# A change to a kernel

A Trainium2 kernel in Tile. Each change is traced through the code before it is run; then its result is given, and at the end why.

## The inputs

From the reference program:

~~~python
D_MODEL = 1024
BATCH = 1
SEQ = 1024
DEPTH = 2
CTX_LEN = 256
GRID_W = 64
HEAD_DIM = 64
AXIS_DIM = HEAD_DIM // 2
ATTN_WIDTH = D_MODEL // 2
N_Q_HEADS = ATTN_WIDTH // HEAD_DIM
N_KV_HEADS = N_Q_HEADS // 4
KV_WIDTH = N_KV_HEADS * HEAD_DIM
FOURIER_WIDTH = D_MODEL // 4
FOURIER_GROUP = 64
N_FOURIER_GROUPS = FOURIER_WIDTH // FOURIER_GROUP
GMLP_WIDTH = D_MODEL // 4
GMLP_HEAD = 64
N_GMLP_HEADS = GMLP_WIDTH // GMLP_HEAD
CHUNK = 128
Q_BLOCK = 128
MIX_WIDTH = ATTN_WIDTH + FOURIER_WIDTH + GMLP_WIDTH
IN_WIDTH = ATTN_WIDTH + 2 * KV_WIDTH + FOURIER_WIDTH + 2 * GMLP_WIDTH
SPLITS = [ATTN_WIDTH, ATTN_WIDTH + KV_WIDTH, ATTN_WIDTH + 2 * KV_WIDTH,
          ATTN_WIDTH + 2 * KV_WIDTH + FOURIER_WIDTH,
          ATTN_WIDTH + 2 * KV_WIDTH + FOURIER_WIDTH + GMLP_WIDTH]
D_FF = 4 * D_MODEL
ROPE_THETA = 10000.0
EPS = 1e-6
kernel_name = 'hybrid_fourier_gmlp_gqa_prefix_dit'
_drawn_inputs = setup_inputs
def setup_inputs(seed: int = 0) -> dict:
    key = jax.random.key(seed)
    ks = jax.random.split(key, 17)
    f32 = jnp.float32
    n = lambda k, s: jax.random.normal(k, s, dtype=f32)
    return {
        'x': n(ks[0], (BATCH, SEQ, D_MODEL)),
        'c': n(ks[1], (BATCH, D_MODEL)),
        'ctx': n(ks[2], (BATCH, CTX_LEN, D_MODEL)),
        'c_ctx': n(ks[3], (D_MODEL,)),
        'w_ada': n(ks[4], (DEPTH, D_MODEL, 6 * D_MODEL)) * (0.5 * D_MODEL ** -0.5),
        'b_ada': n(ks[5], (DEPTH, 6 * D_MODEL)) * 0.01,
        'norm1_g': 1.0 + 0.02 * n(ks[6], (DEPTH, D_MODEL)),
        'norm2_g': 1.0 + 0.02 * n(ks[7], (DEPTH, D_MODEL)),
        'w_in': n(ks[8], (DEPTH, D_MODEL, IN_WIDTH)) * D_MODEL ** -0.5,
        'q_norm_g': 1.0 + 0.02 * n(ks[9], (DEPTH, HEAD_DIM)),
        'k_norm_g': 1.0 + 0.02 * n(ks[10], (DEPTH, HEAD_DIM)),
        'gmlp_v_g': 1.0 + 0.02 * n(ks[11], (DEPTH, GMLP_WIDTH)),
        'w_spatial': n(ks[12], (DEPTH, N_GMLP_HEADS, CHUNK, CHUNK)) * CHUNK ** -0.5,
        'b_spatial': n(ks[13], (DEPTH, N_GMLP_HEADS, CHUNK)) * 0.02,
        'w_out': n(ks[14], (DEPTH, MIX_WIDTH, D_MODEL)) * MIX_WIDTH ** -0.5,
        'w_mlp1': n(ks[15], (DEPTH, D_MODEL, D_FF)) * D_MODEL ** -0.5,
        'w_mlp2': n(ks[16], (DEPTH, D_FF, D_MODEL)) * D_FF ** -0.5,
    }
def setup_inputs(seed=0):
    import zlib
    import numpy as np
    out = dict(_drawn_inputs(seed))
    spreads = {}
    factors = {'ctx': 8.0,
     'c_ctx': 2.922,
     'b_ada': 2.698,
     'norm1_g': 8.0,
     'norm2_g': 4.478,
     'q_norm_g': 8.0,
     'k_norm_g': 8.0,
     'gmlp_v_g': 8.0,
     'b_spatial': 8.0}
    for name, (base, spread) in spreads.items():
        noise = np.random.default_rng([zlib.crc32(name.encode()), seed]).standard_normal(out[name].shape)
        drawn = base * np.exp(spread * noise) if base else spread * noise
        out[name] = __import__('jax').numpy.asarray(drawn.astype(out[name].dtype))
    for name, factor in factors.items():
        out[name] = (out[name] * factor).astype(out[name].dtype)
    return out
~~~

## The kernel

This version passes the check below.

~~~python
from contextlib import ExitStack
import numpy as np
import concourse.bass as bass
import concourse.tile as tile
from concourse import mybir
from concourse._compat import with_exitstack
from concourse.masks import make_identity
from concourse.tile_scheduler import get_on_chip_tiles_written_by_instruction
F32 = mybir.dt.float32
F32R = mybir.dt.float32r
BF16 = mybir.dt.bfloat16
AF = mybir.ActivationFunctionType
ALU = mybir.AluOpType
AX = mybir.AxisListType
P = 128
D = 1024
KC = D // P
SEQ = 1024
CTX = 256
NT = SEQ // P
NCT = CTX // P
DFF = 4096
NFF = DFF // P
HD = 64
NH = 8
EPS = 1e-6
LATE = 2
DEPTH = 2
QUADS = [(0, 1, 2, 3), (4, 5, 6, 7), (8, 9)]
QOF = {t: (qi, i) for qi, q in enumerate(QUADS) for i, t in enumerate(q)}
def _constants():
    n = np.arange(SEQ)
    inv = np.float32(10000.0) ** (-np.arange(0, 32, 2, dtype=np.float32) / np.float32(32))
    inv = inv.astype(np.float32)
    row = (n // 64).astype(np.float32)[:, None] * inv
    col = (n % 64).astype(np.float32)[:, None] * inv
    row = row.astype(np.float32)
    col = col.astype(np.float32)
    rope = np.zeros((2, SEQ, HD), np.float32)
    for a, ang in enumerate((row, col)):
        c = np.cos(ang.astype(np.float64))
        s = np.sin(ang.astype(np.float64))
        rope[0, :, a * 32:a * 32 + 16] = c
        rope[0, :, a * 32 + 16:a * 32 + 32] = c
        rope[1, :, a * 32:a * 32 + 16] = -s
        rope[1, :, a * 32 + 16:a * 32 + 32] = s
    m = np.arange(256)[:, None]
    a = np.arange(256)[None, :]
    dft = np.zeros((256, 7 * 256), np.float64)
    for i, b in enumerate((0, 2, 1)):
        ph = 2 * np.pi * ((m * (4 * a + b)) % 1024) / 1024.0
        dft[:, i * 512:i * 512 + 256] = np.cos(ph) / 32
        dft[:, i * 512 + 256:i * 512 + 512] = -np.sin(ph) / 32
    dft[:, 1536:1792] = -dft[:, 1024:1280]
    d = np.arange(P)
    ph = 2 * np.pi * ((d[:, None] * d[None, :]) % 64) / 64.0
    same = (d[:, None] // 64) == (d[None, :] // 64)
    ch = np.concatenate([np.where(same, np.cos(ph), 0.0), np.where(same, np.sin(ph), 0.0),
                         np.where(same, -np.sin(ph), 0.0)], axis=1) / 8
    return {"rope": rope, "dft": dft.astype(np.float32), "chd": ch.astype(np.float32)}
def allocate_in_order(tc, first, tag_of):
    seen, last = set(), {}
    for ins in tc.nc.cur_bb.bb.instructions[first:]:
        for t in get_on_chip_tiles_written_by_instruction(ins):
            tag = tag_of.get(t.name.rsplit("_", 1)[0])
            if tag is None or t.name in seen:
                continue
            seen.add(t.name)
            prev = last.get(tag)
            if prev is not None and prev is not ins:
                tc.add_manual_dep(ins, prev.name,
                                  mybir.DependencyInfo(mybir.DependencyClass.NoSync, mybir.DependencyReason.DATA),
                                  reason="slot order")
            last[tag] = ins
@with_exitstack
def hybrid_block_kernel(ctx: ExitStack, tc: tile.TileContext, a: dict, out: bass.AP):
    nc = tc.nc
    sb = ctx.enter_context(tc.tile_pool(name="sb", bufs=1))
    ps = ctx.enter_context(tc.tile_pool(name="ps", bufs=1, space=bass.MemoryType.PSUM))
    dr = ctx.enter_context(tc.tile_pool(name="dr", bufs=1, space=bass.MemoryType.DRAM))
    BUFS = {"S": 40, "L": 12, "T": 8, "M": 4, "R": 3, "W1": 8, "W2": 8, "pB": 6}
    cnt = [0]
    tag_of = {}
    first_ins = len(nc.cur_bb.bb.instructions)
    def alloc(tag, shape, dt):
        cnt[0] += 1
        tag_of[f"{tag}_{cnt[0]}"] = tag
        return sb.tile([P] + list(shape), dt, tag=tag, bufs=BUFS[tag], name=f"{tag}_{cnt[0]}")
    def S(*shape, dt=F32):
        return alloc("S", shape, dt)
    def L(*shape, dt=F32):
        return alloc("L", shape, dt)
    def T(*shape, dt=F32R):
        return alloc("T", shape, dt)
    def M(*shape, dt=F32):
        return alloc("M", shape, dt)
    def R(*shape):
        return alloc("R", shape, F32)
    def small(tag, shape, bufs, dt=F32):
        cnt[0] += 1
        tag_of[f"{tag}_{cnt[0]}"] = tag
        return sb.tile([P] + list(shape), dt, tag=tag, bufs=bufs, name=f"{tag}_{cnt[0]}")
    def PA(*shape, dt=F32):
        cnt[0] += 1
        tag_of[f"pA_{cnt[0]}"] = "A"
        return ps.tile([P] + list(shape), dt, tag="A", bufs=2, name=f"pA_{cnt[0]}")
    def PB(*shape, dt=F32):
        cnt[0] += 1
        tag_of[f"pB_{cnt[0]}"] = "B"
        return ps.tile([P] + list(shape), dt, tag="B", bufs=4, name=f"pB_{cnt[0]}")
    def DR(name, *shape):
        return dr.tile(list(shape), F32, tag=name, name=name)
    V, A, E, G = nc.vector, nc.scalar, nc.tensor, nc.gpsimd
    def load(dst, src):
        nc.sync.dma_start(dst, src)
    def store(dst, src):
        nc.sync.dma_start(dst, src)
    def pair(mk, w):
        if 2 * w <= 512:
            t = mk(2, w, dt=F32R)
            return t[:, 0], t[:, 1]
        return mk(w, dt=F32R), mk(w, dt=F32R)
    def bc(ap, shape):
        return ap.to_broadcast(shape)
    ident = small("ident", [P], 1)
    make_identity(nc, ident)
    identr = small("identr", [P], 1, F32R)
    V.tensor_copy(identr, ident)
    mask = small("mask", [4], 1)
    G.memset(mask, 0.0)
    G.memset(mask[:, 0:1], 1.0)
    G.memset(mask[:, 3:4], 1.0)
    cc = M(P)
    load(cc[0:8, :], a["c"].rearrange("o (k p) -> (o k) p", p=P))
    load(cc[8:16, :], a["c_ctx"].rearrange("(k p) -> k p", p=P))
    cps = PB(512)
    E.transpose(cps[:, 0:16], cc[0:16, :], ident[0:16, 0:16])
    sil = small("sil", [16], 1)
    A.activation(sil, cps[:, 0:16], AF.Silu)
    def mm3(o, lh, ll, rh, rl, first, last):
        E.matmul(o, lh, rh, start=first, stop=False)
        E.matmul(o, lh, rl, start=False, stop=False)
        E.matmul(o, ll, rh, start=False, stop=last)
    gates = {}
    mods = {}
    def mod_rows(l, blk, prow, nj):
        bias = M(512)
        src = a["b_ada"][l:l + 1, blk * 512:(blk + 1) * 512]
        load(bias[0:nj, :], bc(src, [nj, 512]))
        rows = M(512)
        V.tensor_add(rows[0:nj, :], prow[0:nj, :], bias[0:nj, :])
        grp, half = blk // 2, blk % 2
        if grp in (2, 5):
            for j in range(nj):
                g = DR(f"gate_{l}_{grp}_{half}_{j}", 1, 512)
                store(g, rows[j:j + 1, :])
                gates[l, grp, half, j] = g
        else:
            tp = PB(4, 2)
            for i in range(4):
                E.transpose(tp[:, i, 0:nj], rows[0:nj, i * P:(i + 1) * P], ident[0:nj, 0:nj])
            if (l, grp) not in mods:
                mods[l, grp] = small(f"mod{grp}", [2, KC], 2)
            mt = mods[l, grp]
            gsl = slice(half * 4, half * 4 + 4)
            for j in range(nj):
                if grp in (1, 4):
                    gn = gn1[l] if grp == 1 else gn2[l]
                    V.scalar_tensor_tensor(mt[:, j, gsl], tp[:, :, j], 1.0, gn[:, gsl], ALU.add, ALU.mult)
                else:
                    V.tensor_copy(mt[:, j, gsl], tp[:, :, j])
    gn1, gn2 = {}, {}
    for nm, dct in (("norm1_g", gn1), ("norm2_g", gn2)):
        raw = M(P)
        load(raw[0:16, :], a[nm].rearrange("l (k p) -> (l k) p", p=P))
        tp = PB(512)
        E.transpose(tp[:, 0:16], raw[0:16, :], ident[0:16, 0:16])
        t = small(nm, [16], 1)
        V.tensor_copy(t, tp[:, 0:16])
        for l in range(DEPTH):
            dct[l] = t[:, l * 8:(l + 1) * 8]
    def ada_on_pe(l, groups):
        pr = {g: PA(2, 512) if False else [PB(512), PB(512)] for g in groups}
        for k in range(KC):
            for g in groups:
                w = L(D)
                load(w, a["w_ada"][l, k * P:(k + 1) * P, g * D:(g + 1) * D])
                for half in range(2):
                    E.matmul(pr[g][half][0:2, :], sil[:, k:16:8], w[:, half * 512:(half + 1) * 512],
                             start=(k == 0), stop=(k == KC - 1))
        for g in groups:
            for half in range(2):
                mod_rows(l, 2 * g + half, pr[g][half], 2)
    def ada_block(l, blk, nj):
        acc = [M(512) for _ in range(nj)]
        for k2 in range(KC // 2):
            w = L(2, 512)
            load(w, a["w_ada"][l, 2 * k2 * P:(2 * k2 + 2) * P, blk * 512:(blk + 1) * 512]
                 .rearrange("(k p) n -> p k n", p=P))
            for kk in range(2):
                k = 2 * k2 + kk
                for j in range(nj):
                    s = sil[:, j * 8 + k:j * 8 + k + 1]
                    if k == 0:
                        V.tensor_scalar_mul(acc[j], w[:, kk, :], s)
                    else:
                        V.scalar_tensor_tensor(acc[j], w[:, kk, :], s, acc[j], ALU.mult, ALU.add)
            yield
        pr = PB(512)
        for j in range(nj):
            E.matmul(pr[0:nj, :], mask[:, 2 * j:2 * j + nj], acc[j], start=(j == 0), stop=(j == nj - 1))
        mod_rows(l, blk, pr, nj)
        yield
    bg = []
    def pump(n=1):
        while n and bg:
            try:
                next(bg[0])
                n -= 1
            except StopIteration:
                bg.pop(0)
    def finish_bg():
        while bg:
            pump()
    def rstd_chain(dst, ssq, n, inv_n):
        v = small("rv", [16], 4)
        r = small("rr", [16], 4)
        t = small("rt", [16], 4)
        V.tensor_scalar(v[:, :n], ssq, inv_n, EPS, ALU.mult, ALU.add)
        A.activation(r[:, :n], v[:, :n], AF.Sqrt)
        V.reciprocal(r[:, :n], r[:, :n])
        V.tensor_mul(t[:, :n], r[:, :n], r[:, :n])
        V.scalar_tensor_tensor(t[:, :n], v[:, :n], -0.5, t[:, :n], ALU.mult, ALU.mult)
        V.scalar_tensor_tensor(dst, t[:, :n], 1.5, r[:, :n], ALU.add, ALU.mult)
    def norm_quad(xt, am, bm, j):
        n = len(xt)
        ssq = small("ssq", [4], 3)
        for i, x in enumerate(xt):
            junk = M(D, dt=BF16)
            A.activation(junk, x, AF.Square, accum_out=ssq[:, i:i + 1])
        rs = small("rs", [4], 3)
        rstd_chain(rs[:, :n], ssq[:, :n], n, 1.0 / D)
        for i, x in enumerate(xt):
            V.tensor_scalar_mul(x, x, rs[:, i:i + 1])
        yh, yl = [], []
        for k2 in range(KC // 2):
            tp = PA(2, 512)
            for kk in range(2):
                k = 2 * k2 + kk
                for i, x in enumerate(xt):
                    E.transpose(tp[:, kk, i * P:(i + 1) * P], x[:, k * P:(k + 1) * P], ident)
                y = M(512)
                w = n * P
                A.activation(y[:, :w], tp[:, kk, :w], AF.Identity, bias=bm[:, j, k:k + 1], scale=am[:, j, k:k + 1])
                h, lo = pair(S, w)
                A.copy(h, y[:, :w])
                V.tensor_sub(lo, y[:, :w], h)
                yh.append(h)
                yl.append(lo)
        return yh, yl
    def split_cols(src, l_ap, c0, w):
        wh, wl = [], []
        for k2 in range(KC // 2):
            raw = R(2, w)
            load(raw, l_ap[2 * k2 * P:(2 * k2 + 2) * P, c0:c0 + w].rearrange("(k p) n -> p k n", p=P))
            for kk in range(2):
                h = alloc("W1", [w], F32R)
                A.copy(h, raw[:, kk, :])
                lo = alloc("W2", [w], F32R)
                V.tensor_sub(lo, raw[:, kk, :], h)
                wh.append(h)
                wl.append(lo)
        return wh, wl
    def rms_heads(t3, sq3, nh, ssq):
        A.activation(sq3, t3, AF.Square)
        V.reduce_sum(ssq, sq3, axis=AX.X)
    def xsrc(l, t):
        if l == 0:
            if t < NT:
                return a["x"][0, t * P:(t + 1) * P, :]
            return a["ctx"][0, (t - NT) * P:(t - NT + 1) * P, :]
        return xout[l - 1, t]
    xout, xmid = {}, {}
    state = {}
    def layer(l):
        last = l == DEPTH - 1
        tiles = list(range(NT)) if last else list(range(NT + NCT))
        quads = [q for q in QUADS if q[0] in tiles]
        am1, bm1 = mods[l, 1], mods[l, 0]
        grow = small("grow", [4, HD], 1)
        for i, nm in enumerate(("q_norm_g", "k_norm_g")):
            load(grow[:, i, :], bc(a[nm][l:l + 1, :], [P, HD]))
            gs = a[nm][l:l + 1, :].rearrange("o (x h d) -> o x h d", x=2, h=2)
            for hh in range(2):
                load(grow[:, 2 + i, :].rearrange("p (x h d) -> p x h d", x=2, h=2)[:, :, hh, :],
                     bc(gs[:, :, 1 - hh, :], [P, 2, 16]))
        rope = []
        for i in range(2):
            rt = L(2, NT, HD)
            for cs in range(2):
                load(rt[:, cs, :, :], a["rope"][cs].rearrange("(t p) d -> p t d", p=P))
            for cs in range(2):
                V.tensor_mul(rt[:, cs], rt[:, cs], bc(grow[:, 2 * cs + i, :].unsqueeze(1), [P, NT, HD]))
            rope.append(rt)
        vg = small("vg", [256], 1)
        load(vg, bc(a["gmlp_v_g"][l:l + 1, :], [P, 256]))
        yq = {}
        for qi, q in enumerate(QUADS):
            if l == 0:
                xt = []
                for t in q:
                    x = L(D)
                    load(x, xsrc(l, t))
                    xt.append(x)
            else:
                xt = state.pop(("x", qi))
            yq[qi] = norm_quad(xt, am1, bm1, 0 if qi < 2 else 1)
        def proj(o, t, wh, wl, w):
            qi, i = QOF[t]
            yh, yl = yq[qi]
            tok = slice(i * P, (i + 1) * P)
            for k in range(KC):
                mm3(o[:, :w], yh[k][:, tok], yl[k][:, tok], wh[k][:, :w], wl[k][:, :w], k == 0, k == KC - 1)
        win = a["w_in"][l]
        def rope_apply(dst, src, nh, t, which):
            rt = rope[which]
            V.tensor_mul(dst, src, bc(rt[:, 0, t, :].unsqueeze(1), [P, nh, HD]))
            m2 = T(512, dt=F32)
            m2v = m2[:, 0:nh * HD].rearrange("p (g h d) -> p g h d", h=2, d=16)
            sv = src.rearrange("p n (x h d) -> p n x h d", x=2, h=2)
            sn = rt[:, 1, t, :].rearrange("p (x h d) -> p x h d", x=2, h=2)
            m5 = m2[:, 0:nh * HD].rearrange("p (n x h d) -> p n x h d", n=nh, x=2, h=2)
            for hh in range(2):
                for x in range(2):
                    V.tensor_mul(m5[:, :, x, hh, :], sv[:, :, x, 1 - hh, :],
                                 bc(sn[:, x, hh, :].unsqueeze(1), [P, nh, 16]))
            V.tensor_add(dst, dst, m2[:, 0:nh * HD].rearrange("p (n d) -> p n d", d=HD))
        kvf = {}
        wh, wl = split_cols(None, win, 512, 512)
        for t in range(NT + NCT):
            need_f = t in tiles
            w = 512 if need_f else 256
            o = PB(512)
            proj(o, t, wh, wl, w)
            st = T(512, dt=F32)
            A.copy(st[:, 128:w], o[:, 128:w])
            sq = T(512, dt=F32)
            kv3 = st[:, 0:128].rearrange("p (n d) -> p n d", d=HD)
            ok = o[:, 0:128].rearrange("p (n d) -> p n d", d=HD)
            ssq = small("kssq", [2], 3)
            rms_heads(ok, sq[:, 0:128].rearrange("p (n d) -> p n d", d=HD), 2, ssq)
            rs = small("krs", [2], 3)
            rstd_chain(rs, ssq, 2, 1.0 / HD)
            if t < NT:
                rope_apply(kv3, ok, 2, t, 1)
            else:
                V.tensor_mul(kv3, ok, bc(grow[:, 1, :].unsqueeze(1), [P, 2, HD]))
            V.tensor_mul(kv3, kv3, bc(rs.unsqueeze(2), [P, 2, HD]))
            d = DR(f"kvf_{l}_{t}", P, 512)
            store(d[:, 0:w], st[:, 0:w])
            kvf[t] = d
            if l == 0:
                pump(1)
        qd = {}
        wh, wl = split_cols(None, win, 0, 512)
        for t in tiles:
            o = PB(512)
            proj(o, t, wh, wl, 512)
            st = T(512, dt=F32)
            sq = T(512, dt=F32)
            s3 = st.rearrange("p (n d) -> p n d", d=HD)
            o3 = o.rearrange("p (n d) -> p n d", d=HD)
            ssq = small("qssq", [8], 3)
            rms_heads(o3, sq.rearrange("p (n d) -> p n d", d=HD), 8, ssq)
            rs = small("qrs", [8], 3)
            rstd_chain(rs, ssq, 8, 1.0 / HD)
            if t < NT:
                rope_apply(s3, o3, 8, t, 0)
            else:
                V.tensor_mul(s3, o3, bc(grow[:, 0, :].unsqueeze(1), [P, 8, HD]))
            V.tensor_mul(s3, s3, bc(rs.unsqueeze(2), [P, 8, HD]))
            d = DR(f"q_{l}_{t}", P, 512)
            store(d, st)
            qd[t] = d
            if l == 0:
                pump(1)
        wsr = R(4, P)
        load(wsr, a["w_spatial"][l].rearrange("h p q -> p h q"))
        wtp = PB(4, P)
        for h in range(4):
            E.transpose(wtp[:, h, :], wsr[:, h, :], ident)
        ws2 = L(2, 4, P, dt=F32R)
        wsh, wsl = ws2[:, 0], ws2[:, 1]
        A.copy(wsh, wtp)
        V.tensor_sub(wsl, wtp, wsh)
        bsp = small("bsp", [4], 1)
        bsr = M(P)
        load(bsr[0:4, :], a["b_spatial"][l])
        btp = PB(512)
        E.transpose(btp[:, 0:4], bsr[0:4, :], ident[0:4, 0:4])
        V.tensor_copy(bsp, btp[:, 0:4])
        mixd = {}
        wh, wl = split_cols(None, win, 1024, 512)
        def gmlp_quad(qi):
            q = QUADS[qi]
            n = len(q)
            gu = L(4, 256)
            vh = [S(4, 2, HD, dt=F32R) for _ in range(2)]
            vl = [S(4, 2, HD, dt=F32R) for _ in range(2)]
            for i, t in enumerate(q):
                o = PB(512)
                proj(o, t, wh, wl, 512)
                A.activation(gu[:, i, :], o[:, 0:256], AF.Gelu_apprx_tanh)
                gv = T(512, dt=F32)
                A.activation(gv[:, 0:256], o[:, 256:512], AF.Gelu_apprx_tanh)
                g3 = gv[:, 0:256].rearrange("p (n d) -> p n d", d=HD)
                s3 = gv[:, 256:512].rearrange("p (n d) -> p n d", d=HD)
                ssq = small("gssq", [4], 3)
                rms_heads(g3, s3, 4, ssq)
                rs = small("grs", [4], 3)
                rstd_chain(rs, ssq, 4, 1.0 / HD)
                V.tensor_mul(g3, g3, bc(rs.unsqueeze(2), [P, 4, HD]))
                V.tensor_mul(gv[:, 0:256], gv[:, 0:256], vg)
                for j in range(2):
                    A.copy(vh[j][:, i], g3[:, 2 * j:2 * j + 2, :])
                    V.tensor_sub(vl[j][:, i], g3[:, 2 * j:2 * j + 2, :], vh[j][:, i])
            for j in range(2):
                o = PB(2, 4, HD)
                for hh in range(2):
                    h = 2 * j + hh
                    mm3(o[:, hh, 0:n, :], wsh[:, h, :], wsl[:, h, :], vh[j][:, 0:n, hh, :], vl[j][:, 0:n, hh, :],
                        True, True)
                for hh in range(2):
                    h = 2 * j + hh
                    u = gu[:, 0:n, h * HD:(h + 1) * HD]
                    V.scalar_tensor_tensor(u, o[:, hh, 0:n, :], bsp[:, h:h + 1], u, ALU.add, ALU.mult)
            for j in range(2):
                tp = PB(512)
                for i in range(n):
                    E.transpose(tp[:, i * P:(i + 1) * P], gu[:, i, j * P:(j + 1) * P], ident)
                m = T(512, dt=F32)
                A.copy(m[:, :n * P], tp[:, :n * P])
                d = DR(f"mixg_{l}_{qi}_{j}", P, 512)
                store(d[:, :n * P], m[:, :n * P])
                mixd[qi, 6 + j] = d
        def fourier():
            def tables(*wanted):
                th, tl = {}, {}
                for nm, c0 in wanted:
                    for mt in range(2):
                        raw = R(512)
                        load(raw, a["dft"][mt * P:(mt + 1) * P, c0:c0 + 512])
                        h = alloc("W1", [512], F32R)
                        A.copy(h, raw)
                        lo = alloc("W2", [512], F32R)
                        V.tensor_sub(lo, raw, h)
                        th[nm, mt], tl[nm, mt] = h, lo
                return th, tl
            def zsplit(src):
                h = S(2, 256, dt=F32R)
                A.copy(h, src)
                lo = S(2, 256, dt=F32R)
                V.tensor_sub(lo, src, h)
                return h, lo
            def pos_dft(terms, ch):
                o = PB(512)
                n = len(terms) * 2
                i = 0
                for (zh, zl), nm in terms:
                    for mt in range(2):
                        c = slice(ch * P, (ch + 1) * P)
                        mm3(o, zh[:, mt, c], zl[:, mt, c], th[nm, mt], tl[nm, mt], i == 0, i == n - 1)
                        i += 1
                h = S(512, dt=F32R)
                A.copy(h, o)
                lo = S(512, dt=F32R)
                V.tensor_sub(lo, o, h)
                return h, lo
            def ch_dft(o, f, neg):
                fh, fl = f
                mm3(o, chh[:, 0:P], chl[:, 0:P], fh[:, 0:256], fl[:, 0:256], True, False)
                s = 2 if neg else 1
                mm3(o, chh[:, s * P:(s + 1) * P], chl[:, s * P:(s + 1) * P], fh[:, 256:512], fl[:, 256:512],
                    False, True)
            th, tl = tables((0, 0), (2, 512))
            chr_ = R(512)
            load(chr_[:, 0:384], a["chd"])
            chh = S(512, dt=F32R)
            A.copy(chh[:, 0:384], chr_[:, 0:384])
            chl = S(512, dt=F32R)
            V.tensor_sub(chl[:, 0:384], chr_[:, 0:384], chh[:, 0:384])
            yield
            fj = []
            for j in range(4):
                f = S(2, 256)
                for i in range(2):
                    load(f[:, i, :], kvf[2 * j + i][:, 256:512])
                fj.append(f)
            s02, s13 = S(2, 256), S(2, 256)
            V.tensor_add(s02, fj[0], fj[2])
            V.tensor_add(s13, fj[1], fj[3])
            yield
            V.tensor_sub(fj[0], fj[0], fj[2])
            V.tensor_sub(fj[1], fj[1], fj[3])
            yield
            V.tensor_add(fj[2], s02, s13)
            V.tensor_sub(fj[3], s02, s13)
            yield
            z = []
            for f in fj:
                z.append(zsplit(f))
                yield
            d02, d13, z0, z2 = z
            fts = [[T(512, dt=F32) for _ in range(2)] for _ in range(2)]
            for ch in range(2):
                ft = fts[ch]
                f0 = pos_dft([(z0, 0)], ch)
                yield
                f2 = pos_dft([(z2, 2)], ch)
                yield
                o = PB(2, 256)
                ch_dft(o[:, 0, :], f0, False)
                ch_dft(o[:, 1, :], f2, False)
                for i in range(2):
                    for j in range(2):
                        A.copy(ft[i][:, 2 * j::4], o[:, j, i * P:(i + 1) * P])
                yield
            if not last:
                fc = S(2, 256)
                for i in range(2):
                    load(fc[:, i, :], kvf[NT + i][:, 256:512])
                A.mul(fc, fc, 2.0)
                zc = zsplit(fc)
                for ch in range(2):
                    f = pos_dft([(zc, 0)], ch)
                    yield
                    o = PB(512)
                    ch_dft(o[:, 0:256], f, False)
                    m = T(512, dt=F32)
                    A.copy(m[:, 0:256], o[:, 0:256])
                    d = DR(f"mixf_{l}_2_{ch}", P, 512)
                    store(d[:, 0:256], m[:, 0:256])
                    mixd[2, 4 + ch] = d
                    yield
            th, tl = tables((1, 1024), (3, 1280))
            yield
            for ch in range(2):
                ft = fts[ch]
                f1 = pos_dft([(d02, 1), (d13, 3)], ch)
                yield
                o = PB(2, 256)
                ch_dft(o[:, 0, :], f1, False)
                ch_dft(o[:, 1, :], f1, True)
                for i in range(2):
                    A.copy(ft[i][:, 1::4], o[:, 0, i * P:(i + 1) * P])
                    hi = 255 - i * P
                    stop = hi - P
                    A.copy(ft[i][:, 3::4], o[:, 1, hi:(stop if stop >= 0 else None):-1])
                    d = DR(f"mixf_{l}_{i}_{ch}", P, 512)
                    store(d, ft[i])
                    mixd[i, 4 + ch] = d
                yield
        kh, kl, vs = {}, {}, {}
        def keys_values(qi):
            q = QUADS[qi]
            n = len(q)
            kv = L(4, 256)
            for i, t in enumerate(q):
                load(kv[:, i, :], kvf[t][:, 0:256])
            w = n * P
            for h in range(2):
                kk = kv[:, 0:n, h * HD:(h + 1) * HD].unsqueeze(2)
                kth, ktl = pair(S, w)
                th_, tl_ = (x.rearrange("p (n b d) -> p n b d", b=2, d=HD) for x in (kth, ktl))
                A.copy(th_, bc(kk, [P, n, 2, HD]))
                V.tensor_sub(tl_, bc(kk, [P, n, 2, HD]), th_)
                dh, dl = pair(S, w)
                for src, dst, dct in ((kth, dh, kh), (ktl, dl, kl)):
                    tp = PB(512, dt=F32R)
                    for i in range(n):
                        E.transpose(tp[:, i * P:(i + 1) * P], src[:, i * P:(i + 1) * P], identr)
                    A.copy(dst, tp[:, 0:w])
                    dct[h, qi] = dst
            vv = L(4, 2, 2, HD, dt=F32R)
            v4 = kv[:, 0:n, 128:256].rearrange("p n (h d) -> p n h d", h=2)
            A.copy(vv[:, 0:n, :, 0, :], v4)
            V.tensor_sub(vv[:, 0:n, :, 1, :], v4, vv[:, 0:n, :, 0, :])
            vs[qi] = vv
        mixa = {}
        def prepare(qi, hp):
            q = QUADS[qi]
            n = len(q)
            qt = S(n, 2, HD)
            for i, t in enumerate(q):
                load(qt[:, i].rearrange("p a b -> p (a b)"), qd[t][:, hp * P:(hp + 1) * P])
            res = []
            qss = pair(S, n * P)
            qTs = pair(S, n * P)
            for hh in range(2):
                qs = qss[hh].rearrange("p (n b d) -> p n b d", b=2, d=HD)
                A.copy(qs[:, :, 0, :], qt[:, :, hh, :])
                V.tensor_sub(qs[:, :, 1, :], qt[:, :, hh, :], qs[:, :, 0, :])
                tp = PB(512, dt=F32R)
                for i in range(n):
                    E.transpose(tp[:, i * P:(i + 1) * P], qss[hh][:, i * P:(i + 1) * P], identr)
                A.copy(qTs[hh], tp[:, 0:n * P])
                res.append(qTs[hh].rearrange("p (n q) -> p n q", n=n))
            return res
        def flat(ap):
            return ap.rearrange("p a b -> p (a b)")
        def scores(u, b):
            kvh = u["hp"] // 2
            big = u["big"]
            sB = PB(512)
            sA = PA(2, 512) if big else None
            for k in u["keys"]:
                w = len(QUADS[k]) * P
                o = sA[:, k, :] if k < 2 else sB[:, 0:w]
                E.matmul(o, u["qT"][:, b, :], kh[kvh, k], start=True, stop=False)
                E.matmul(o, u["qT"][0:HD, b, :], kl[kvh, k][0:HD, :], start=False, stop=True)
            mx = small("mx", [3], 4)
            V.reduce_max(mx[:, 0:1], sB[:, 0:256], axis=AX.X)
            if big:
                V.reduce_max(mx[:, 1:2], flat(sA), axis=AX.X)
                V.tensor_scalar(mx[:, 2:3], mx[:, 0:1], mx[:, 1:2], -0.125, ALU.max, ALU.mult)
            else:
                V.tensor_scalar_mul(mx[:, 2:3], mx[:, 0:1], -0.125)
            p2 = alloc("pB", [256], F32)
            A.activation(p2, sB[:, 0:256], AF.Exp, bias=mx[:, 2:3], scale=0.125, accum_out=u["den"][:, b, 0:1])
            u["pb"].append(p2)
            if big:
                p1 = L(D)
                A.activation(p1, flat(sA), AF.Exp, bias=mx[:, 2:3], scale=0.125, accum_out=u["den"][:, b, 1:2])
                u["pa"].append(p1)
        def weigh(u, ci):
            n = len(QUADS[u["qi"]])
            w = n * P
            k, i = u["chunks"][ci]
            tp = PB(512)
            for b in range(n):
                src = u["pa"][b][:, (k * 4 + i) * P:(k * 4 + i + 1) * P] if k < 2 else u["pb"][b][:, i * P:(i + 1) * P]
                E.transpose(tp[:, b * P:(b + 1) * P], src, ident)
            ph = T(512)
            A.copy(ph[:, :w], tp[:, :w])
            pl = T(512)
            V.tensor_sub(pl[:, :w], tp[:, :w], ph[:, :w])
            return ph, pl
        def values(u, ci, ph, pl):
            n = len(QUADS[u["qi"]])
            w = n * P
            k, i = u["chunks"][ci]
            if ci == 0:
                u["o"] = PB(512)
            o = u["o"]
            vv = flat(vs[k][:, i, u["hp"] // 2])
            end = ci == len(u["chunks"]) - 1
            if not end:
                E.matmul(o[:, :w], vv, ph[:, :w], start=(ci == 0), stop=False)
            E.matmul(o[0:HD, :w], vv[:, 0:HD], pl[:, :w], start=False, stop=False)
            if end:
                E.matmul(o[:, :w], vv, ph[:, :w], start=False, stop=True)
        def gather(u):
            n = len(QUADS[u["qi"]])
            w = n * P
            hh, pr = u["hh"], u["pair"]
            if hh == 0:
                pr["rd"] = small("rd", [4, 2], 2)
                pr["un"] = M(512)
            rd, den, o = pr["rd"], u["den"], u["o"]
            if u["big"]:
                V.tensor_add(rd[:, 0:n, hh], den[:, 0:n, 0], den[:, 0:n, 1])
                V.reciprocal(rd[:, 0:n, hh], rd[:, 0:n, hh])
            else:
                V.reciprocal(rd[:, 0:n, hh], den[:, 0:n, 0])
            t = M(512)
            A.copy(t[0:HD, :w], o[HD:P, :w])
            V.tensor_add(pr["un"][hh * HD:(hh + 1) * HD, :w], o[0:HD, :w], t[0:HD, :w])
            if hh == 1:
                rw = M(4, 2, HD)
                V.tensor_copy(rw[:, 0:n], bc(rd[:, 0:n].unsqueeze(3), [P, n, 2, HD]))
                rb = PB(512)
                for b in range(n):
                    E.matmul(rb[:, b * P:(b + 1) * P], flat(rw[:, b]), ident, start=True, stop=True)
                m = S(512)
                V.tensor_mul(m[:, :w], pr["un"][:, :w], rb[:, :w])
                mixa[u["qi"], u["hp"]] = m
        def unit(qi, head, pairs):
            keys = (2,) if qi == 2 else (2, 0, 1)
            return {"qi": qi, "hp": head // 2, "hh": head % 2, "keys": keys, "big": qi < 2,
                    "pair": pairs.setdefault((qi, head // 2), {}), "pa": [], "pb": [],
                    "chunks": [(k, i) for k in keys for i in range(len(QUADS[k]))]}
        pairs = {}
        rounds = []
        for qi in range(2):
            for head in range(NH):
                us = [unit(qi, head, pairs)]
                if qi == 0 and not last:
                    us.append(unit(2, head, pairs))
                rounds.append(us)
        def begin(us):
            for u in us:
                if u["hh"] == 0:
                    u["pair"]["qT"] = prepare(u["qi"], u["hp"])
                u["qT"] = u["pair"]["qT"][u["hh"]]
                u["den"] = small("den", [4, 2], 4)
            return [(u, b) for u in us for b in range(len(QUADS[u["qi"]]))]
        late = []
        def drain(n):
            while len(late) > n:
                late.pop(0)()
        def attention():
            pend = begin(rounds[0])
            yield
            for u, b in pend:
                scores(u, b)
                yield
            for ri, us in enumerate(rounds):
                pend = begin(rounds[ri + 1]) if ri + 1 < len(rounds) else []
                nb = len(pend)
                steps = [(us[0], ci) for ci in range(2)]
                for u in us[1:]:
                    steps += [(u, ci) for ci in range(len(u["chunks"]))]
                steps += [(us[0], ci) for ci in range(2, len(us[0]["chunks"]))]
                ns = len(steps)
                for si, (u, ci) in enumerate(steps):
                    parts = weigh(u, ci)
                    late.append(lambda u=u, ci=ci, parts=parts: values(u, ci, *parts))
                    if ci == len(u["chunks"]) - 1:
                        late.append(lambda u=u: gather(u))
                    drain(LATE)
                    while pend and (nb - len(pend)) * (ns - 2) < nb * si:
                        scores(*pend.pop(0))
                    yield
                while pend:
                    scores(*pend.pop(0))
            drain(0)
        att = attention()
        quads_left = list(range(len(quads)))
        gmlp_quad(0)
        for qi in range(3):
            keys_values(qi)
        next(att)
        gmlp_quad(1)
        if not last:
            gmlp_quad(2)
        bg.append(fourier())
        for i, _ in enumerate(att):
            pump()
        finish_bg()
        mh, ml = {}, {}
        for qi, q in enumerate(quads):
            w = len(q) * P
            for k in range(KC):
                if k < 4:
                    src = mixa[qi, k]
                else:
                    src = T(512, dt=F32)
                    load(src[:, :w], mixd[qi, k][:, :w])
                h, lo = pair(S, w)
                A.copy(h, src[:, :w])
                V.tensor_sub(lo, src[:, :w], h)
                mh[qi, k], ml[qi, k] = h, lo
        am2, bm2 = mods[l, 4], mods[l, 3]
        y2 = {}
        xt = {}
        for half in range(2):
            wh, wl = split_cols(None, a["w_out"][l], half * 512, 512)
            gt = []
            for j in range(1 if last else 2):
                g = T(512, dt=F32)
                load(g, bc(gates[l, 2, half, j], [P, 512]))
                gt.append(g)
            for t in tiles:
                qi, i = QOF[t]
                if half == 0:
                    xt[t] = L(D)
                    load(xt[t], xsrc(l, t))
                o = PB(512)
                tok = slice(i * P, (i + 1) * P)
                for k in range(KC):
                    mm3(o, mh[qi, k][:, tok], ml[qi, k][:, tok], wh[k], wl[k], k == 0, k == KC - 1)
                tm = M(512)
                V.tensor_mul(tm, o, gt[0 if t < NT else 1])
                xs = xt[t][:, half * 512:(half + 1) * 512]
                V.tensor_add(xs, xs, tm)
                if half == 1:
                    d = DR(f"xmid_{l}_{t}", P, D)
                    store(d, xt[t])
                    xmid[l, t] = d
                    if t == QUADS[qi][-1]:
                        y2[qi] = norm_quad([xt[i] for i in QUADS[qi]], am2, bm2, 0 if qi < 2 else 1)
        w1d, w2d = a["w_mlp1"][l], a["w_mlp2"][l]
        def split_mlp(c):
            r1 = R(KC, P)
            load(r1, w1d[:, c * P:(c + 1) * P].rearrange("(k p) f -> p k f", p=P))
            r2 = R(D)
            load(r2, w2d[c * P:(c + 1) * P, :])
            res = []
            for raw, tag in ((r1.rearrange("p k f -> p (k f)"), "W1"), (r2, "W2")):
                hs, ls = [], []
                for half in range(2):
                    s = raw[:, half * 512:(half + 1) * 512]
                    h = alloc(tag, [512], F32R)
                    A.copy(h, s)
                    lo = alloc(tag, [512], F32R)
                    V.tensor_sub(lo, s, h)
                    hs.append(h)
                    ls.append(lo)
                res.append((hs, ls))
            return res
        def w1_group(wt, qi):
            hs, ls = wt
            w = len(QUADS[qi]) * P
            yh, yl = y2[qi]
            o = PB(512)
            for k in range(KC):
                f = slice((k % 4) * P, (k % 4 + 1) * P)
                mm3(o[:, :w], hs[k // 4][:, f], ls[k // 4][:, f], yh[k], yl[k], k == 0, k == KC - 1)
            r = M(512)
            A.activation(r[:, :w], o[:, :w], AF.Relu)
            V.tensor_mul(r[:, :w], o[:, :w], r[:, :w])
            h, lo = pair(T, w)
            A.copy(h, r[:, :w])
            V.tensor_sub(lo, r[:, :w], h)
            return h, lo
        acc = {}
        def w2_tile(wt, hT, t, c):
            hs, ls = wt
            qi, i = QOF[t]
            hh, hl = hT[qi]
            tok = slice(i * P, (i + 1) * P)
            o = PA(2, 512)
            for half in range(2):
                mm3(o[:, half, :], hh[:, tok], hl[:, tok], hs[half], ls[half], True, True)
            of = o.rearrange("p a b -> p (a b)")
            if c == 0:
                acc[t] = L(D)
                A.copy(acc[t], of)
            else:
                V.tensor_add(acc[t], of, acc[t])
        def finish(t, g2):
            xm = L(D)
            load(xm, xmid[l, t])
            j = 0 if t < NT else 1
            for half in range(2):
                s = slice(half * 512, (half + 1) * 512)
                V.tensor_mul(acc[t][:, s], acc[t][:, s], g2[j, half])
            V.tensor_add(acc[t], acc[t], xm)
            if last:
                store(out[0, t * P:(t + 1) * P, :], acc[t])
            else:
                d = DR(f"xout_{l}_{t}", P, D)
                store(d, acc[t])
                xout[l, t] = d
        wts = split_mlp(0)
        hT = {qi: w1_group(wts[0], qi) for qi in range(len(quads))}
        if not last:
            for blk in (10, 11):
                bg.append(ada_block(l, blk, 2))
            for blk in range(12):
                bg.append(ada_block(l + 1, blk, 2 if blk < 4 else 1))
        for c in range(NFF):
            nxt = split_mlp(c + 1) if c + 1 < NFF else None
            nh = {}
            if c == NFF - 1:
                g2 = {}
                for j in range(1 if last else 2):
                    for half in range(2):
                        g = S(512)
                        load(g, bc(gates[l, 5, half, j], [P, 512]))
                        g2[j, half] = g
            if c == NFF - 2:
                finish_bg()
            for i, t in enumerate(tiles):
                w2_tile(wts[1], hT, t, c)
                if 0 < c < NFF - 2 and i in (2, 5, 8):
                    pump(1)
                if nxt is not None and i in (1, 4, 7):
                    qi = (i - 1) // 3
                    if qi < len(quads):
                        nh[qi] = w1_group(nxt[0], qi)
                if c == NFF - 1:
                    finish(t, g2)
            wts, hT = nxt, nh
        if not last:
            for qi, q in enumerate(QUADS):
                state["x", qi] = [acc[t] for t in q]
    ada_on_pe(0, (0, 1))
    for blk in range(4, 10):
        bg.append(ada_block(0, blk, 2))
    for l in range(DEPTH):
        layer(l)
    allocate_in_order(tc, first_ins, tag_of)
_INS = ["x", "c", "ctx", "c_ctx", "w_ada", "b_ada", "norm1_g", "norm2_g", "w_in", "q_norm_g", "k_norm_g",
        "gmlp_v_g", "w_spatial", "b_spatial", "w_out", "w_mlp1", "w_mlp2"]
def kernel(**inputs):
    import concourse.bacc as _bacc
    import concourse.tile as _tile
    from concourse.bass_utils import run_bass_kernel_spmd as _run
    nc = _bacc.Bacc("TRN2", target_bir_lowering=False, num_devices=1)
    arrays, args = {}, {}
    data = {k: np.ascontiguousarray(inputs[k]) for k in _INS}
    data.update(_constants())
    for name, v in data.items():
        arrays[f"in_{name}"] = v
        args[name] = nc.dram_tensor(f"in_{name}", v.shape, mybir.dt.from_np(v.dtype), kind="ExternalInput").ap()
    res = nc.dram_tensor("out_x", (1, SEQ, D), F32, kind="ExternalOutput").ap()
    with _tile.TileContext(nc) as tc:
        hybrid_block_kernel(tc, args, res)
    r = _run(nc, [arrays], core_ids=[0])
    return r.results[0]["out_x"]
~~~

## The check

Each version is built for the chip and then run in the instruction-level simulator with its race detector on. The run must end, and the outputs must be finite and agree with the reference within bounds. A version can fail by a data race, a semaphore race, a deadlock, NaN or inf, wrong values, a read of memory that it has not written, or a refusal by the build. The simulator fills memory that was never written with NaN and refuses most reads of bytes that still belong to an earlier tile. Tile gives a tile its slot at its first write; tiles of one tag take their slots in the order in which the code first writes them, while other ready work may be reordered; a deadlock over slots is found when the kernel is built. The race detector takes semaphore waits and drains, with what follows from them, as order. Queue order serves between TensorE's matmuls and transposes, except in the row-tile case below; on another engine it does not order a compute instruction's write after an earlier compute instruction's read, whatever the distance. It also counts as data races, when nothing orders them, two engines on one PSUM bank and 32-partition quadrant, reads included; two matmuls from different row tiles of one tiling mode into one bank and quadrant; and two Pool instructions in which different Q7 cores both read or both write the same 16 partitions, the cores being counted from each operand's start partition. A wait on an engine's compute instruction covers its earlier compute instructions. Most reads of SBUF or PSUM bytes last written under another tensor's name are refused, padding included.

## Change 1, to the kernel above

~~~diff
--- before.py
+++ after.py
@@ -745,7 +745,8 @@
             gmlp_quad(2)
         bg.append(fourier())
         for i, _ in enumerate(att):
-            pump()
+            if i % 4 == 0:
+                pump()
         finish_bg()
         mh, ml = {}, {}
         for qi, q in enumerate(quads):
~~~

### Trace

1. The diff has one hunk, in `layer`. The loop over `att` called `pump()` on every trip; it now calls it when `i % 4 == 0`. No shape, index or semaphore line changes. What moves is where the `bg` generators (remaining `ada_block`s, then `fourier`) emit instructions relative to attention. Tags touched by the interleaving: M (4), L (12), S (40), T (8), R, W1, W2 and PSUM B (4).

2. What is in `bg` at layer 0? Six `ada_block(0, blk, 2)` for blk 4..9, each with 4 yields in the `k2` loop plus 1 at the end: 30 yields. The key/value loop pumps 10 times and the query loop 10 times, so 20 are used and blk 4..7 are spent. Blk 8 and blk 9 remain, 10 yields, then `fourier()`.

3. Trip numbers of attention at layer 0: `next(att)` takes the first yield. Six score yields follow (4 blocks of quad 0, 2 of quad 2), i = 0..5. Rounds 0..7 have 12 steps each (10 chunks plus 2), so round r starts at i = 6 + 12r.
   Before the change, blk 8 and 9 ran at i = 0..9. After it, blk 8 runs at i = 0, 4, 8, 12, 16 and blk 9 at i = 20, 24, 28, 32, 36.

4. Does the S tag overflow, since `fourier` now sits beside more `mixa` tiles? It runs at pumps 11..33, i = 40..128. Near i = 90: 10 key tiles, 6 `mixa` tiles, 5 for `prepare`, and for `fourier` 8 z tiles, `chh`, `chl` and 4 of `f0`, `f2`: 35. The scores of round 7 are emitted in round 6, so the old `qTs` are dead by then. 35 is under 40, so S has room.

5. Does the M tag hold, now that `ada_block` overlaps gathers? `acc = [M(512) for _ in range(nj)]` is first written at k = 0 and lives until `E.matmul(pr[0:nj, :], mask..., acc[j], ...)` in the last yield. `gather` writes `t = M(512)` and, for `hh == 0`, `pr["un"] = M(512)`, which lives until the `hh == 1` gather.
   Round 0: the quad 2 unit ends at si = 3; with LATE = 2 its gather pops at si = 5, i = 11. Live M: two of blk 8's acc, `t`, `un2`: 4, which fits, and `t` dies at once.
   At i = 16 blk 8 ends and its acc tiles die at the matmul before `bias` and `rows` need slots; `un2` remains.
   The quad 0 unit ends at si = 11, i = 17; its gather pops at i = 19. Live: `un2`, `un0`.
   At i = 20 blk 9 first writes its two acc tiles: 4 live, the tag is full.

6. Next M request: round 1, si = 5, i = 23, quad 2 head 1, `A.copy(t[0:HD, :w], o[HD:P, :w])`. Which slot can come free?
   `un2` is released by `V.tensor_mul(m[:, :w], pr["un"][:, :w], rb[:, :w])` in this gather, behind the `tensor_add` that reads this very `t`. `un0` is released by the gather at i = 31, which needs its own `t`, later in M order. So only blk 9's acc can free it.

7. Could the scheduler hoist blk 9's end, emitted at i = 36? Its adds need only `w` and `sil`, but its `pr = PB(512)` is a B tile. `allocate_in_order` adds an edge between successive first writers of each tag, B included. The gather at i = 23 has `rb = PB(512)`, first written by `E.matmul(rb..., flat(rw[:, b]), ident, ...)`, before `pr` in B order. That matmul reads `rw = M(4, 2, HD)`, which comes after `t` in M order.
   So `t` waits for acc, acc for the matmul into `pr`, `pr` for `rb`, `rb` for `rw`, and `rw` for `t`. The cycle closes whatever else is reordered.

8. Did the former interleaving meet this? blk 9 ended at i = 9, before the first gather at i = 11, so acc and `un` never coexisted. At layer 1 `bg` holds only `fourier`, which uses no M tile.

9. Remaining places: `fourier` holds four `fts` T tiles for longer, but the M cycle comes first. Operand types and access patterns are untouched and Tile adds the waits for slot reuse, so no race or uninitialised read is introduced by the moved calls themselves.

10. Forecast: the four M slots are taken by `un2`, `un0` and blk 9's two acc tiles when `t` is requested at i = 23, and the tag order forbids every release. This holds on every schedule, so the build should report a deadlock over slots.

Verdict before the run: it deadlocks (chance of passing: 4 in 100).

### Result

The version deadlocked.

~~~text
DeadlockException: Deadlock detected!
Tile W1_1842_6624 (needed by I-6625, InstTensorCopy from kernel.py::268) is waiting for a slot of tag 'W1' of pool 'sb' (bufs=8); all of that tag's slots are held by W1_1389_5121, W1_1392_5127, W1_1395_5133, W1_1398_5139, W1_870_3435, W1_873_3441, W1_876_3447, W1_879_3453.
Tile R_1851_6642 (needed by I-6643, InstDMACopy from kernel.py::115) is waiting for a slot of tag 'R' of pool 'sb' (bufs=3); all of that tag's slots are held by R_1841_6622, R_1846_6632, R_881_3457.
Tile M_759_3072 (needed by I-3073, InstTensorCopy from kernel.py::676) is waiting for a slot of tag 'M' of pool 'sb' (bufs=4); all of that tag's slots are held by M_667_2776, M_725_2967, M_741_3015, M_742_3016.
Tile pA_816_3257 (needed by I-3260, InstMatmult from kernel.py::619) is waiting for a slot of tag 'A' of pool 'ps' (bufs=2); all of that tag's slots are held by pA_767_3094, pA_807_3231.
If the tiles on a line above must be live at the same time, raise bufs= for their tag or give some of them another tag.
  line 909, in kernel: with _tile.TileContext(nc) as tc:
~~~

## Trying a fix

Steps 5 to 7 found it: `M_759_3072` is the gather's `t`, held out by `un2` (`M_667_2776`), `un0` (`M_725_2967`) and blk 9's accumulators (`M_741_3015`, `M_742_3016`). The repair tried here ends queued `ada_block`s before gathers and thins only `fourier`; SBUF has likely no room for more M.

~~~diff
--- before.py
+++ after.py
@@ -746,5 +746,5 @@
         bg.append(fourier())
         for i, _ in enumerate(att):
-            if i % 4 == 0:
+            if len(bg) > 1 or i % 4 == 0:
                 pump()
         finish_bg()
~~~

At layer 0 blk 8 and blk 9 again take i = 0..9, before the first gather at i = 11, so their accumulators never meet `un`. `fourier` starts at i = 10, then runs every fourth trip. Its four `fts` stay in T longer, leaving two weigh pairs, and the context `m` must wait for one; its pumps fall away from unit starts. S peaks near 33 of 40. A slot cycle hidden by the first remains the main risk. Chance of passing: 86 in 100.

The patched version passed the check.

The pass confirms that the slot cycle is gone and that `fourier` at the new spacing closes no other; the forecast's S peak was not measured, and the patched version was not run on a chip. "its pumps fall away from unit starts" is false: at layer 0 some follow si = 2, where quad 2's unit starts, and at layer 1 the pump at i = 4 follows si = 0. The patch cures the fault and gives up thinning blk 8 and blk 9.

## Why change 1 failed

A tile that waits for a slot of a full tag needs one holder whose release does not itself wait for that tile. The order in which the code first writes the tiles of each tag and `"M": 4` decide the case, because that order extends a wait across tags M and B. Before the change a plain `pump()` on each trip ended blk 9 at i = 9, ahead of the first gather. The waits of W1, R and pA are likely consequences.

The trace in hindsight. Steps 5 to 7 decided it and hold. Recounting allocations from blk 9's start gives M_759 for `t` at i = 23, and M_725 for the `un` opened at i = 19. Step 4's sum recounts to 35, though it samples one moment only. The result settles the doubt in step 7 whether the scheduler could hoist blk 9's end. Step 9's remark on the `fts` T tiles is settled for the patched version, which holds them over the longer spacing, though from earlier trips, and was built and passed. No step rested on left-out lines.

To carry over. When a change re-times a background generator, list the tiles that it and the foreground each hold across yields under one tag, and count them at every new overlap. Where a tag is full, follow each holder's release through the forced first-write order of every tag on its path.
